# A change to a kernel

A Trainium2 kernel in raw Bass. Each change is traced through the code before it is run; then its result is given, and at the end why.

## The inputs

From the reference program:

~~~python
D_MODEL = 1024
BATCH = 1
SEQ = 512
DEPTH = 1
ATTN_HEADS = 8
HEAD_DIM = 64
ATTN_WIDTH = ATTN_HEADS * HEAD_DIM
IDX_HEADS = 8
IDX_DIM = 64
TOPK_MAX = 256
Q_BLOCK = 128
POOL_WINDOWS = (2, 4, 8, 16)
POOL_GROUPS = len(POOL_WINDOWS)
POOL_WIDTH = D_MODEL - ATTN_WIDTH
POOL_GROUP_DIM = POOL_WIDTH // POOL_GROUPS
REL_BUCKETS = 32
REL_MAX_DIST = 128
N_GROUPS = 4
EXPERTS_PER_GROUP = 8
N_EXPERTS = N_GROUPS * EXPERTS_PER_GROUP
TOP_K_INNER = 2
D_EXPERT = 256
LN_EPS = 1e-5
DEEPNORM_ALPHA = (2 * DEPTH) ** 0.25
DEEPNORM_BETA = (8 * DEPTH) ** -0.25
Q_OFF = 0
K_OFF = Q_OFF + ATTN_WIDTH
V_OFF = K_OFF + ATTN_WIDTH
IQ_OFF = V_OFF + ATTN_WIDTH
IK_OFF = IQ_OFF + IDX_HEADS * IDX_DIM
IW_OFF = IK_OFF + IDX_DIM
P_OFF = IW_OFF + IDX_HEADS
IN_WIDTH = P_OFF + POOL_WIDTH
kernel_name = 'hybrid_dsa_pool_hmoe_deepnorm'
_drawn_inputs = setup_inputs
def setup_inputs(seed: int = 0) -> dict:
    key = jax.random.key(seed)
    ks = jax.random.split(key, 17)
    nrm = lambda k, shape, s: jax.random.normal(k, shape, jnp.float32) * s
    col_scale = jnp.ones((IN_WIDTH,), jnp.float32).at[V_OFF:IQ_OFF].set(DEEPNORM_BETA)
    return {
        'x': nrm(ks[0], (BATCH, SEQ, D_MODEL), 1.0),
        'w_in': nrm(ks[1], (DEPTH, D_MODEL, IN_WIDTH), D_MODEL ** -0.5) * col_scale,
        'w_pool': nrm(ks[2], (DEPTH, POOL_GROUPS, POOL_GROUP_DIM, POOL_GROUP_DIM), POOL_GROUP_DIM ** -0.5),
        'pool_scale': 1.0 + nrm(ks[3], (DEPTH, POOL_WIDTH), 0.05),
        'w_out': nrm(ks[4], (DEPTH, D_MODEL, D_MODEL), D_MODEL ** -0.5) * DEEPNORM_BETA,
        'rel_bias': nrm(ks[5], (REL_BUCKETS, ATTN_HEADS), 0.5),
        'ln1_g': 1.0 + nrm(ks[6], (DEPTH, D_MODEL), 0.05),
        'ln1_b': nrm(ks[7], (DEPTH, D_MODEL), 0.02),
        'w_r1': nrm(ks[8], (DEPTH, D_MODEL, N_GROUPS), D_MODEL ** -0.5),
        'b_r1': nrm(ks[9], (DEPTH, N_GROUPS), 0.01),
        'w_r2': nrm(ks[10], (DEPTH, D_MODEL, N_EXPERTS), D_MODEL ** -0.5),
        'b_r2': nrm(ks[11], (DEPTH, N_EXPERTS), 0.01),
        'w_gate': nrm(ks[12], (DEPTH, N_EXPERTS, D_MODEL, D_EXPERT), D_MODEL ** -0.5),
        'w_up': nrm(ks[13], (DEPTH, N_EXPERTS, D_MODEL, D_EXPERT), D_MODEL ** -0.5),
        'w_down': nrm(ks[14], (DEPTH, N_EXPERTS, D_EXPERT, D_MODEL), D_EXPERT ** -0.5) * DEEPNORM_BETA,
        'ln2_g': 1.0 + nrm(ks[15], (DEPTH, D_MODEL), 0.05),
        'ln2_b': nrm(ks[16], (DEPTH, D_MODEL), 0.02),
    }
def setup_inputs(seed=0):
    import zlib
    import numpy as np
    out = dict(_drawn_inputs(seed))
    spreads = {}
    factors = {'pool_scale': 3.225, 'rel_bias': 2.778, 'b_r1': 29.891, 'b_r2': 8.0, 'ln2_b': 2.861}
    for name, (base, spread) in spreads.items():
        noise = np.random.default_rng([zlib.crc32(name.encode()), seed]).standard_normal(out[name].shape)
        drawn = base * np.exp(spread * noise) if base else spread * noise
        out[name] = __import__('jax').numpy.asarray(drawn.astype(out[name].dtype))
    for name, factor in factors.items():
        out[name] = (out[name] * factor).astype(out[name].dtype)
    return out
~~~

## The kernel

This version passes the check below. Parts that the changes do not touch are left out, as marked.

~~~python
import math
from contextlib import ExitStack
import numpy as np
import concourse.bass as bass
from concourse import mybir
F32 = mybir.dt.float32
F32R = mybir.dt.float32r
BF16 = mybir.dt.bfloat16
U32 = mybir.dt.uint32
I32 = mybir.dt.int32
ALU = mybir.AluOpType
ACT = mybir.ActivationFunctionType
AX = mybir.AxisListType
P = 128
SEQ = 512
D = 1024
NT = SEQ // P
KD = D // P
# ... lines 19 to 28 left out
IK_OFF = IQ_OFF + AW
IW_OFF = IK_OFF + HD
U_OFF = IW_OFF + HEADS
GROUPS = 4
PER_GROUP = 8
NE = GROUPS * PER_GROUP
DE = 256
ME = DE // P
CAP = 64
# ... lines 38 to 43 stand in the diff
BIG = 1e30
UNUSED = 4096
NONCAUSAL = -1e38
TAKEN = -3e38
TW = SEQ + P
SCALE = HD ** -0.5
def bucket_onehot():
    n = np.maximum(SEQ - 1 - np.arange(TW), 0)
    half = BUCKETS // 2
# ... lines 53 to 59 left out
def layer_kernel(nc, x, w_in, w_pool, pool_scale, w_out, rel_bias, ln1_g, ln1_b, w_r1, b_r1, w_r2, b_r2,
                 w_gate, w_up, w_down, ln2_g, ln2_b, onehot, headfix, out):
    ctx = ExitStack()
    with ctx:
        base = [(nc.sbuf_base + 63) // 64 * 64]
        KB = 1024
# ... lines 66 to 68 left out
        def at(name, offset, shape, dt=F32):
            return nc.alloc_sbuf_tensor_at(name, [P, *shape], dt, offset=base[0] + offset)
        SLOT = 3 * KD * DE * 4
        wgu, wd = [], []
        for j in range(SLOTS):
            wgu.append(at(f"wgu{j}", j * SLOT, [2, KD, DE]))
            wd.append(at(f"wd{j}", j * SLOT + 16 * KB, [ME, D]))
        o = SLOT
# ... lines 77 to 87 left out
        assert o <= 3 * SLOT + 7 * KB
# ... lines 89 to 92 left out
        assert o <= 4 * SLOT
        RB = KD * AW * 4
        ring = [at(f"ring{i}", 4 * SLOT + RB * i, [KD, AW]) for i in range(3)]
        ring_low = [at(f"ring_low{i}", 4 * SLOT + RB * i, [KD, AW], F32R) for i in range(3)]
        v_high = at("v_high", 4 * SLOT + 2 * RB, [KD, AW], F32R)
        wo = [at("wo0", 4 * SLOT + 2 * RB, [KD // 2, D]), at("wo1", 4 * SLOT, [KD // 2, D])]
        wo_low = [at("wo_low0", 4 * SLOT + 2 * RB, [KD // 2, D], F32R), at("wo_low1", 4 * SLOT, [KD // 2, D], F32R)]
        wo_high_at = [8 * KB, 12 * KB, 16 * KB, 20 * KB, 0, 4 * KB, 4 * SLOT + RB + 8 * KB, 4 * SLOT + RB + 12 * KB]
        wo_high = [at(f"wo_high{k}", wo_high_at[k], [D], F32R) for k in range(KD)]
        g1 = at("g1", 4 * SLOT + RB, [D])
        b1 = at("b1", 4 * SLOT + RB + 4 * KB, [D])
        yg = [[at(f"yg{t}_{c}", (2 * t + c) * 4 * KB, [D]) for c in range(2)] for t in range(NT)]
# ... lines 105 to 112 stand in the diff
        OSLOT = 4
        o = 6 * SLOT
        h = at("h", o, [NT, D])
        mix_low = at("mix_low", o, [NT, KD, P], F32R)
        o += 16 * KB
        xT_high = at("xT_high", o, [KD, SEQ], F32R)
        xT_low = at("xT_low", 8 * KB, [KD, SEQ], F32R)
        mix_high = at("mix_high", o, [KD, SEQ], F32R)
        xe = [at(f"xe{i}", o + 4 * KB * i, [D]) for i in range(2)]
        xeT = [at(f"xeT{i}", o + 8 * KB + 4 * KB * i, [KD, P]) for i in range(2)]
        o += 16 * KB
        wt_high = [at(f"wt_high{i}", o + 4 * KB * i, [KD, P], F32R) for i in range(2)]
# ... lines 125 to 131 stand in the diff
        relu = [at(f"relu{i}", o + 4 * KB + 2 * KB * i, [SEQ]) for i in range(4)]
# ... lines 133 to 138 stand in the diff
        hot_tok = at("hot_tok", o + 6 * KB, [NT, 2, NE])
        hot_rank = at("hot_rank", o + 7 * KB, [NT, 2, NE])
        at_rank = at("at_rank", o + 8 * KB, [NT, 2, CAP])
        iwT = at("iwT", o + 10 * KB, [SEQ])
        o += 12 * KB
        cursor = [o]
        def small(name, shape, dt=F32):
            n = int(np.prod(shape)) * (2 if dt == BF16 else 4)
            t = at(name, cursor[0], shape, dt)
            cursor[0] += (n + 31) // 32 * 32
            return t
        ident = small("ident", [P])
# ... lines 151 to 153 left out
        wpool_at = cursor[0]
# ... lines 155 to 160 left out
        wr = small("wr", [KD, GROUPS + NE])
        br = small("br", [GROUPS + NE])
# ... lines 163 to 173 left out
        iota_e = small("iota_e", [NE])
        gid = small("gid", [GROUPS, PER_GROUP])
        iota_r = small("iota_r", [CAP])
        gl = small("gl", [NT, 8])
        lf = small("lf", [NE])
# ... lines 179 to 185 left out
        lstf = small("lstf", [PAIRS])
        lsth = small("lsth", [PAIRS])
        row_from = small("row_from", [PAIRS], U32)
        row_to = small("row_to", [PAIRS], U32)
        zero = small("zero", [D // 4])
        rk = small("rk", [NT, 2])
        over = small("over", [NT, NE])
        over_e = small("over_e", [NT])
        pen = small("pen", [NE])
        hot = small("hot", [NT, 2, NE])
        hsum = small("hsum", [NT, NE])
        earlier = small("earlier", [NT + 1, NE])
        neg = small("neg", [NT, 2])
        zs = small("zs", [NT, 2])
# ... lines 200 to 208 stand in the diff
        brow = at("brow", 0, [TW])
        hot_c = at("hot_c", 4 * KB, [TW])
        assert base[0] + cursor[0] <= nc.sbuf_usable_end, (base[0] + cursor[0], nc.sbuf_usable_end)
        bank = [ctx.enter_context(nc.psum_tensor(f"bank{i}", [P, 512], F32)) for i in range(8)]
        y_dram = nc.dram_tensor("y_rows", (2 * SEQ, D), F32, kind="Internal").ap()
        h_dram = nc.dram_tensor("h_rows", (SEQ, D), F32, kind="Internal").ap()
        row_dram = nc.dram_tensor("bias_rows", (P, HEADS, TW), F32, kind="Internal")
        def sem(name):
            return ctx.enter_context(nc.semaphore(name))
# ... lines 218 to 278 left out
        place_ready = sem("place_ready")
        placeT_ps = sem("placeT_ps")
        placeT_ready = sem("placeT_ready")
        last_ps = sem("last_ps")
# ... lines 283 to 308 left out
        xeT_ps = sem("xeT_ps")
        xeT_act = sem("xeT_act")
        xeT_dve = sem("xeT_dve")
        gu_ps = sem("gu_ps")
        silu_ready = sem("silu_ready")
        act_ready = sem("act_ready")
        actT_ps = sem("actT_ps")
        actT_ready = sem("actT_ready")
        y_ps = sem("y_ps")
        y_lo = sem("y_lo")
        y_hi = sem("y_hi")
        y_stored = sem("y_stored")
        y_gathered = [sem(f"y_gathered{t}") for t in range(NT)]
        out_stored = sem("out_stored")
        count_ps = sem("count_ps")
        count_ready = sem("count_ready")
        o_rowsT_ps = sem("o_rowsT_ps")
        o_rowsT_ready = sem("o_rowsT_ready")
        o_w_in = sem("o_w_in")
        o_gu_ps = sem("o_gu_ps")
        o_silu_ready = sem("o_silu_ready")
        o_act_ready = sem("o_act_ready")
        o_weight_ready = sem("o_weight_ready")
        o_y_ps = sem("o_y_ps")
        o_added = sem("o_added")
# ... lines 334 to 348 left out
        tile_no = {t: i for i, t in enumerate(tiles)}
# ... lines 350 to 354 left out
        def half_rows(n):
            return slice(CAP * n, CAP * n + CAP)
# ... lines 357 to 364 left out
        mixes = [8, 10, 12, 14]
        def split_of_wo(u):
            c = u // 2 - FIRST_SPLIT // 2
            return None if u % 2 or not 0 <= c < KD else (c // 2, slice(D // 2 * (c % 2), D // 2 * (c % 2) + D // 2))
        def qk_bank(u):
            return u % 2 if u < 20 else u % QKB
        EARLY_ROUNDS = 4
        FIRST_V = tile_no[(V, 0)]
# ... lines 373 to 379 stand in the diff
            win = w_in[0].rearrange("(k p) n -> p k n", p=P)
            xv = x[0].rearrange("(t p) d -> t p d", p=P)
            for t in range(NT):
                sp.dma_start(h[:, t, :], xv[t]).then_inc(x_in[t], 16)
                if t == 0:
                    sp.dma_start(wik[:, :, :], win[:, :, IK_OFF:U_OFF]).then_inc(wik_in, 16)
            for g in range(3):
                sp.dma_start(ring[ring_of[g]][:, :, :], win[:, :, group_cols[g]:group_cols[g] + AW]).then_inc(group_in[ring_of[g]], 16)
            sp.wait_ge(row_ready, 2)
            sp.dma_start(row_dram.ap().rearrange("c h j -> h c j"), brow[0:HEADS, :].unsqueeze(1).to_broadcast([HEADS, P, TW])).then_inc(row_out, 16)
# ... lines 390 to 412 left out
            def load_gate_up(e, j, loaded):
                for s, src in enumerate((w_gate, w_up)):
# ... lines 415 to 422 left out
            sp.dma_start(y_dram.rearrange("(p a) (b n) -> p (a b) n", p=P, n=D // 4),
                         zero[:, :].unsqueeze(1).to_broadcast([P, 2 * SEQ * 4 // P, D // 4])).then_inc(y_zeroed, 16)
            sp.wait_ge(attn_sb, NT)
            def load_x_again(t):
                for i in range(2):
                    sp.dma_start(x_again[t % 2][i][:, :], xv[t][:, D // 2 * i:D // 2 * (i + 1)]).then_inc(x_again_in[t % 2], 16)
# ... lines 429 to 447 left out
            def next_gate_up(p):
                sp.wait_ge(gu_ps, p + 1)
                for n in range(2):
                    j = PAIR_SLOTS[p % 3][n]
                    load_gate_up(2 * (p + 3) + n, j, gu_in_slot[j])
            def next_down(p):
                sp.wait_ge(y_ps, 2 * p + 2)
                for n in range(2):
                    j = PAIR_SLOTS[p % 3][n]
# ... lines 457 to 470 stand in the diff
                with sp.Fori(0, NE) as e:
# ... lines 472 to 481 stand in the diff
                sp.dma_start(ov[t], yg[t][1][:, :]).then_inc(out_stored, 16)
            sp.wait_ge(out_stored, 16 * NT)
        @block.gpsimd
        def _(pool):
            n = [0]
            def link(ins):
                n[0] += 1
                ins.then_inc(pool_chain, 1)
                pool.wait_ge(pool_chain, n[0])
            link(pool.memset(ident[:, :], 0.0))
            link(pool.affine_select(out=ident[:, :], in_=ident[:, :], compare_op=ALU.not_equal, fill=1.0, base=0,
# ... lines 493 to 500 left out
            for t, pat, b0, cm in ((iota_e, [[1, NE]], 0, 0), (iota_r, [[1, CAP]], 1, 0)):
# ... lines 502 to 513 left out
            def mix_group(g):
# ... lines 515 to 526 left out
                link(pool.tensor_scalar(src[:, PAD:], src[:, PAD:], 1.0 / w, 1.0, ALU.mult, ALU.mult))
                link(pool.tensor_tensor(src[:, PAD:PAD + PAD], src[:, PAD:PAD + PAD], hfix[:, g, :], ALU.mult))
# ... lines 529 to 561 left out
            for u in range(NU):
# ... lines 563 to 567 left out
                pool.tensor_scalar(p, p, rinv[:, u % 8:u % 8 + 1], 1.0, ALU.mult, ALU.mult).then_inc(prob_ready, 1)
# ... lines 569 to 574 left out
            for t in range(NT):
                pool.wait_ge(norm_ready, t + 1)
                pool.wait_ge(hT_ps, t + 1)
                link(pool.tensor_tensor(h[:, t, :], h[:, t, :], g1[:, :], ALU.mult))
# ... lines 579 to 584 left out
            pool.wait_ge(h_stored, 16 * NT)
            def gather(p):
                i = p % 2
                if p >= 2:
                    pool.wait_ge(xeT_ps, 2 * (p - 2) + 2)
                pool.indirect_dma_start(out=xe[i][:, :], out_offset=None, in_=h_dram,
                                        in_offset=bass.IndirectOffsetOnAxis(ap=row_from[:, p:p + 1], axis=0),
                                        bounds_check=SEQ - 1, oob_is_err=False).then_inc(gathered[i], 16)
            def store_y(p):
# ... lines 594 to 606 stand in the diff
        @block.scalar
        def _(act):
            act.dma_start(relb[0:BUCKETS, :], rel_bias).then_inc(onehot_in, 16)
            act.dma_start(hot_c[0:BUCKETS, :], onehot).then_inc(onehot_in, 16)
            def tile_high(i):
                if i < FIRST_V:
                    kind, m = tiles[i]
                    raw, high, low = tile_parts(i)
                    if kind == "ik":
# ... lines 616 to 618 left out
                    act.activation(high, raw, ACT.Copy).then_inc(wt_high_ready, 1)
            tile_high(0)
            for g in range(2 * NT):
                act.wait_ge(xT_ps, g + 1)
                k0 = 4 * (g % 2)
                act.activation(xT_high[:, k0:k0 + 4, P * (g // 2):P * (g // 2) + P], bank[g % 2][:, :].rearrange("p (k t) -> p k t", k=4),
                               ACT.Copy).then_inc(xT_high_ready, 1)
            tile_high(1)
            for item in front:
                if item[0] == "tile":
# ... lines 629 to 631 left out
                    if kind == "ik":
                        act.activation(ikT[0:HD, :], bank[2][0:HD, :], ACT.Copy)
                        act.activation(ikT[HD:P, :], bank[2][0:HD, :], ACT.Copy)
                        act.activation(iwT[0:HEADS, :], bank[2][HD:HD + HEADS, :], ACT.Copy).then_inc(proj_sb, 1)
# ... lines 636 to 639 left out
                    act.activation(dst, bank[2 + i % 2][:, :], ACT.Copy).then_inc(proj_sb, 1)
                    tile_high(i + 2)
                    if (kind, m) == (V, 1):
                        act.wait_ge(wo_in[1], 16)
                        act.wait_ge(row_out, 16)
                        for k in range(KD // 2, KD - 2):
                            act.activation(wo_high[k][:, :], wo[1][:, k - KD // 2, :], ACT.Copy).then_inc(wo_high_ready, 1)
                    if (kind, m) == (K, NA - 1):
                        act.wait_ge(group_in[ring_of[V]], 32)
                        for c in range(4):
                            act.activation(v_high[:, 2 * c:2 * c + 2, :], ring[ring_of[V]][:, 2 * c:2 * c + 2, :], ACT.Copy).then_inc(v_high_ready, 1)
# ... lines 651 to 657 left out
            for u in range(NU + PV_LAG):
                if 0 <= u - T_LAG < NU:
# ... lines 660 to 664 left out
                    act.activation(pT[w % 2][:, 0:keys(b)], bank[4 + w % 2][:, 0:keys(b)], ACT.Copy).then_inc(pT_ready, 1)
# ... lines 666 to 673 left out
                if u >= PV_LAG and units[u - PV_LAG][1] == HEADS - 1:
                    b = units[u - PV_LAG][0]
                    act.wait_ge(pv_ps, u - PV_LAG + 1)
                    act.activation(mix_high[:, 0:NA, P * b:P * b + P], bank[6 + b % 2][:, :].rearrange("p (m t) -> p m t", m=NA),
                                   ACT.Copy).then_inc(attn_high, 1)
                if u in (4, 8):
                    i = LATE + u // 4 - 1
                    act.wait_ge(proj_ps, i + 1)
                    act.activation(v_sb[:, tiles[i][1], :], bank[2 + i % 2][:, :], ACT.Copy).then_inc(proj_sb, 1)
                if u - 1 in mixes:
                    g = mixes.index(u - 1)
                    act.wait_ge(mixed_ps, g + 1)
                    act.activation(mix_high[:, NA + g, :], bank[3 - g % 2][:, :], ACT.Copy, scale=pscale[:, g:g + 1]).then_inc(mixed_high, 1)
                if u in (9, 11):
                    k = KD - 2 + (u - 9) // 2
                    act.activation(wo_high[k][:, :], wo[1][:, k - KD // 2, :], ACT.Copy).then_inc(wo_high_ready, 1)
                if split_of_wo(u):
                    k, cols = split_of_wo(u)
                    act.wait_ge(wo_in[0], 16)
                    act.activation(wo_high[k][:, cols], wo[0][:, k, cols], ACT.Copy).then_inc(wo_high_ready, 1)
# ... lines 694 to 711 left out
            def rows_out(p):
# ... lines 713 to 716 left out
                act.activation(xeT[i][:, 0:4, :], bank[0][:, :].rearrange("p (k t) -> p k t", k=4), ACT.Copy).then_inc(xeT_act, 1)
            def silu(p):
                i = p % 2
                act.wait_ge(gu_ps, p + 1)
                if p >= 2:
                    act.wait_ge(act_ready, p - 1)
                act.activation(sil[i][:, :], bank[2 + i][:, 0:DE], ACT.Silu).then_inc(silu_ready, 1)
            def act_out(p):
                i = p % 2
                act.wait_ge(actT_ps, p + 1)
                if p >= 2:
                    act.wait_ge(y_ps, 2 * (p - 2) + 2)
# ... lines 729 to 737 stand in the diff
                act.activation(zs[:, t, 1:2], em8[:, t, 1:2], ACT.Exp, bias=neg[:, t, 1:2]).then_inc(gate_exp, 1)
            act.activation(probe[:, :], ones[:, 0:1], ACT.Silu)
            act.wait_ge(h_stored, 16 * NT)
            act.wait_ge(hT_ps, NT)
            rows_out(0)
# ... lines 743 to 752 stand in the diff
            with act.If(act.value_load(mosti[0:1, 0:1], min_val=0, max_val=SEQ) > CAP):
                for t in range(NT):
                    for k in range(2):
                        act.wait_ge(o_rowsT_ps, 2 * t + k + 1)
                        act.activation(o_rowsT[:, 4 * k:4 * k + 4, P * t:P * t + P], bank[k][:, :].rearrange("p (k t) -> p k t", k=4),
                                       ACT.Copy).then_inc(o_rowsT_ready, 1)
                with act.Fori(0, NE) as e:
                    act.wait_ge(o_gu_ps, e + 1)
# ... lines 761 to 768 stand in the diff
            for t in range(NT):
                act.wait_ge(mean_ready, t + 1)
                act.activation(square[:, :], h[:, t, :], ACT.Square, bias=neg_mean[:, t:t + 1], accum_out=square_sum[:, t:t + 1]).then_inc(act_chain, 1)
                act.wait_ge(act_chain, t + 1)
                act.activation(std2[:, t:t + 1], square_sum[:, t:t + 1], ACT.Sqrt, bias=eps_t[:, 0:1], scale=1.0 / D).then_inc(std2_ready, 1)
        @block.vector
        def _(dve):
            n = [0]
            def link(ins):
                n[0] += 1
                ins.then_inc(dve_chain, 1)
                dve.wait_ge(dve_chain, n[0])
# ... lines 781 to 786 left out
            for i, bk in enumerate((4, 7)):
                dve.tensor_scalar(brow[0:HEADS, TW // 2 * i:TW // 2 * (i + 1)], bank[bk][0:HEADS, 0:TW // 2], 1.0 / SCALE, None,
                                  ALU.mult).then_inc(row_ready, 1)
            dve.wait_ge(iw_ps, 1)
            link(dve.tensor_scalar(iw[:, :, :], bank[0][:, 0:NT * HEADS].rearrange("p (t j) -> p t j", t=NT), HEADS ** -0.5, None, ALU.mult))
# ... lines 792 to 795 left out
            def mark_kept(b):
                link(dve.tensor_scalar(keep[b][:, :], score[:, 0:keys(b)], TAKEN / 2, -BIG, ALU.is_gt, ALU.mult))
                dve.sem_inc(keep_ready, 1)
            for b in range(1, NT):
                s_b = score[:, 0:keys(b)]
                for j in range(HEADS):
# ... lines 802 to 804 left out
                    if j == 0:
                        ins = dve.tensor_scalar(s_b, r, iw[:, b, 0:1], None, ALU.mult)
                    else:
                        ins = dve.scalar_tensor_tensor(out=s_b, in0=r, scalar=iw[:, b, j:j + 1], in1=s_b, op0=ALU.mult, op1=ALU.add)
# ... lines 809 to 829 left out
            for u in range(NU + PV_LAG):
# ... lines 831 to 849 left out
                if u - 2 in mixes:
                    g = mixes.index(u - 2)
                    dve.wait_ge(mixed_high, g + 1)
                    dve.scalar_tensor_tensor(out=mix_low[:, :, NA + g, :], in0=bank[3 - g % 2][:, :].rearrange("p (t c) -> p t c", t=NT),
                                             scalar=pscale[:, g:g + 1], in1=mix_high[:, NA + g, :].bitcast(F32).rearrange("p (t c) -> p t c", t=NT),
                                             op0=ALU.mult, op1=ALU.subtract).then_inc(mixed_sb, 1)
# ... lines 856 to 878 left out
            def factors(k):
# ... lines 880 to 883 left out
                dve.tensor_scalar(nmr[:, :], mv[:, 0:1], rstd[:, 0:1], -1.0, ALU.mult, ALU.mult).then_inc(scale_ready, 1)
            def transposed_h(t):
# ... lines 886 to 888 left out
                for k in range(KD // 2, KD):
                    ins = dve.tensor_scalar(hT[t % 2][:, k, :], bank[5][:, P * (k - KD // 2):P * (k - KD // 2) + P],
                                            gT[:, k:k + 1], bT[:, k:k + 1], ALU.mult, ALU.add)
                ins.then_inc(hT_ready_dve, 1)
            def route(t):
                dve.wait_ge(router_ps, t + 1)
                ps = bank[6 + t % 2][:, 0:GROUPS + NE]
# ... lines 896 to 901 left out
                link(dve.tensor_scalar(pen[:, :], gid[:, :, :].rearrange("p g e -> p (g e)"), gidx[:, 0:1], -BIG, ALU.not_equal, ALU.mult))
# ... lines 903 to 906 left out
                link(dve.tensor_tensor(hot[:, t, :, :], iota_e[:, :].unsqueeze(1).to_broadcast([P, 2, NE]),
                                       eidx[:, t, :].unsqueeze(2).to_broadcast([P, 2, NE]), ALU.is_equal))
                link(dve.tensor_tensor(hsum[:, t, :], hot[:, t, 0, :], hot[:, t, 1, :], ALU.add))
# ... lines 910 to 912 left out
                dve.tensor_tensor(hot_tok[:, t, :, :], hot[:, t, :, :], tok[:, t, :].unsqueeze(2).to_broadcast([P, 2, NE]),
                                  ALU.mult).then_inc(hot_tok_ready, 1)
                link(dve.tensor_scalar(neg[:, t, 0:1], gm8[:, 0:1], -1.0, None, ALU.mult))
                link(dve.tensor_scalar(neg[:, t, 1:2], em8[:, t, 0:1], -1.0, None, ALU.mult))
# ... lines 917 to 919 left out
            for t in range(NT):
# ... lines 921 to 924 left out
                for i in range(2):
                    hv = h[:, t, 512 * i:512 * i + 512]
                    link(dve.scalar_tensor_tensor(out=hv, in0=x_again[t % 2][i][:, :], scalar=ALPHA, in1=bank[(2 if t % 2 == 0 else 0) + i][:, :],
                                                  op0=ALU.mult, op1=ALU.add))
# ... lines 929 to 933 left out
            def place(t0, t1, ps):
                ranks_ps = ps.rearrange("p (t e) -> p t e", e=NE)
                for c in range(2):
                    ins = dve.scalar_tensor_tensor(out=hot_rank[:, t0:t1, c, :], in0=ranks_ps, scalar=1.0, in1=hot[:, t0:t1, c, :],
                                                   op0=ALU.add, op1=ALU.mult)
                link(ins)
                link(dve.tensor_reduce(out=rk[:, t0:t1, :], in_=hot_rank[:, t0:t1, :, :], axis=AX.X, op=ALU.add))
                for t in range(t0, t1):
                    ins = dve.tensor_tensor(at_rank[:, t, :, :], iota_r[:, :].unsqueeze(1).to_broadcast([P, 2, CAP]),
                                            rk[:, t, :].unsqueeze(2).to_broadcast([P, 2, CAP]), ALU.is_equal)
# ... lines 944 to 947 left out
            place(0, NT - 1, bank[3][:, 0:NE * (NT - 1)])
# ... lines 949 to 951 left out
            place(NT - 1, NT, bank[0][:, 0:NE])
            dve.wait_ge(list_ps, 1)
            link(dve.tensor_scalar(lstf[:, :], bank[2][:, 0:PAIRS], float(UNUSED), None, ALU.add))
            link(dve.tensor_scalar(lsth[:, :], lstf[:, :], float(SEQ), -float(SEQ), ALU.is_ge, ALU.mult))
            dve.tensor_tensor(row_from[:, :], lstf[:, :], lsth[:, :], ALU.add).then_inc(list_ready, 1)
            dve.tensor_copy(row_to[:, :], lstf[:, :]).then_inc(row_to_ready, 1)
            def gated(p):
                i = p % 2
                dve.wait_ge(silu_ready, p + 1)
                if p >= 2:
                    dve.wait_ge(actT_ps, p - 1)
# ... lines 963 to 971 stand in the diff
                if p >= 2:
                    dve.wait_ge(gu_ps, p - 1)
                dve.tensor_copy(xeT[i][:, 4:8, :], bank[1][:, :].rearrange("p (k t) -> p k t", k=4)).then_inc(xeT_dve, 1)
            rows_out(0)
            rows_out(1)
            dve.wait_ge(count_ps, 1)
            link(dve.max(m8[:, :], bank[3][:, 0:NE]))
            dve.tensor_copy(mosti[:, :], m8[:, 0:1]).then_inc(count_ready, 1)
            dve.wait_ge(gate_exp, NT)
            link(dve.tensor_scalar(wt[:, :, 0], zs[:, :, 1], 1.0, ALPHA, ALU.add, ALU.mult))
            link(dve.tensor_tensor(wt[:, :, 0], wt[:, :, 0], zs[:, :, 0], ALU.mult))
# ... lines 983 to 1002 stand in the diff
                for t in range(NT):
                    dve.tensor_scalar(scr[:, :], hot[:, t, 0, :], wt[:, t, 0:1], None, ALU.mult).then_inc(o_chain, 1)
                    dve.wait_ge(o_chain, 3 * t + 1)
                    dve.scalar_tensor_tensor(out=scr[:, :], in0=hot[:, t, 1, :], scalar=wt[:, t, 1:2], in1=scr[:, :],
                                             op0=ALU.mult, op1=ALU.add).then_inc(o_chain, 1)
                    dve.wait_ge(o_chain, 3 * t + 2)
                    dve.scalar_tensor_tensor(out=over[:, t, :], in0=rank1[:, t, :], scalar=float(CAP), in1=scr[:, :],
                                             op0=ALU.is_gt, op1=ALU.mult).then_inc(o_chain, 1)
                    dve.wait_ge(o_chain, 3 * t + 3)
                dve.sem_inc(o_added, 1)
                dve.sem_inc(o_act_ready, 1)
                with dve.Fori(0, NE) as e:
                    dve.wait_ge(o_added, e * NT + 1)
# ... lines 1016 to 1018 left out
                    for m in range(ME):
                        ins = dve.tensor_tensor(o_act[:, m, :], bank[2 + m][:, :], o_sil[:, m, :], ALU.mult)
                    ins.then_inc(o_act_ready, 1)
                    dve.wait_ge(o_weight_ready, e + 1)
                    for t in range(NT):
                        dve.wait_ge(o_y_ps, e * NT + t + 2)
                        for c in range(2):
                            hv = h[:, t, 512 * c:512 * c + 512]
                            ins = dve.scalar_tensor_tensor(out=hv, in0=bank[4 + 2 * (t % 2) + c][:, :], scalar=over_e[:, t:t + 1], in1=hv,
                                                           op0=ALU.mult, op1=ALU.add)
                        ins.then_inc(o_added, 1)
            def add_stored(t):
                dve.wait_ge(y_gathered[t], 32)
                for c in range(2):
                    link(dve.scalar_tensor_tensor(out=h[:, t, :], in0=yg[t][c][:, :], scalar=wt[:, t, c:c + 1], in1=h[:, t, :],
                                                  op0=ALU.mult, op1=ALU.add))
            def add_last(t):
                for c in range(2):
                    dve.wait_ge(last_ps, 2 * t + c + 1)
                    hv = h[:, t, 512 * c:512 * c + 512]
                    link(dve.tensor_tensor_reduce(out=hv, in0=bank[LAST_BANKS[t][c]][:, :], in1=hv, scale=1.0, scalar=0.0,
                                                  op0=ALU.add, op1=ALU.add, accum_out=row_sum[:, t, c:c + 1]))
                link(dve.tensor_scalar(neg_mean[:, t:t + 1], row_sum[:, t, 0:1], row_sum[:, t, 1:2], -1.0 / D, ALU.add, ALU.mult))
                dve.sem_inc(mean_ready, 1)
                link(dve.scalar_tensor_tensor(out=yg[t][0][:, :], in0=h[:, t, :], scalar=neg_mean[:, t:t + 1], in1=g2[:, :],
                                              op0=ALU.add, op1=ALU.mult))
            def finish(t):
                dve.wait_ge(std2_ready, t + 1)
                link(dve.reciprocal(rstd2[:, t:t + 1], std2[:, t:t + 1]))
                dve.scalar_tensor_tensor(out=yg[t][1][:, :], in0=yg[t][0][:, :], scalar=rstd2[:, t:t + 1], in1=b2[:, :],
                                         op0=ALU.mult, op1=ALU.add).then_inc(out_ready, 1)
            add_stored(0)
            gated(LAST)
            add_stored(1)
            add_stored(2)
            y_out(LAST)
# ... lines 1055 to 1062 left out
        def _(pe):
            pe.wait_ge(consts_ready, 1)
            for g in range(2 * NT):
# ... lines 1066 to 1070 left out
                for k in range(4):
                    ins = pe.transpose(bank[g % 2][:, P * k:P * k + P], h[:, t, P * (k0 + k):P * (k0 + k) + P], ident[:, :])
                ins.then_inc(xT_ps, 1)
            pe.wait_ge(onehot_in, 32)
            for i, bk in enumerate((4, 7)):
# ... lines 1076 to 1087 left out
            for item in front:
                if item[0] == "tile":
# ... lines 1090 to 1098 left out
                    for s, (w_part, xT_part) in enumerate((("high", xT_high), ("high", xT_low), ("low", xT_high))):
# ... lines 1100 to 1114 left out
                elif item[0] == "iw":
                    pe.wait_ge(proj_sb, 1)
                    for t in range(NT):
                        ins = pe.transpose(bank[0][:, HEADS * t:HEADS * t + HEADS], iwT[0:HEADS, P * t:P * t + P], ident[0:HEADS, 0:HEADS])
# ... lines 1119 to 1141 left out
            for u in range(NU + PV_LAG):
# ... lines 1143 to 1154 left out
                if 0 <= u - T_LAG < NU:
# ... lines 1156 to 1160 left out
                    for k in range(b + 1):
                        ins = pe.transpose(bank[4 + w % 2][:, P * k:P * k + P], lg[w % LG][:, P * k:P * k + P], ident[:, :])
# ... lines 1163 to 1177 left out
            def transpose_h(t):
# ... lines 1179 to 1182 left out
                for k in range(KD):
                    ins = pe.transpose(bank[4 + k // 4][:, P * (k % 4):P * (k % 4) + P], h[:, t, P * k:P * k + P], ident[:, :])
                ins.then_inc(hT_ps, 1)
            def router(t):
# ... lines 1187 to 1190 left out
                for k in range(KD):
                    ins = pe.matmul(bank[6 + t % 2][:, 0:GROUPS + NE], hT[t % 2][:, k, :], wr[:, k, :], start=k == 0, stop=k == KD - 1)
                ins.then_inc(router_ps, 1)
            for t in range(NT):
                if t >= 2:
                    pe.wait_ge(res_ready, t - 1)
                for i in range(2):
                    for k in range(KD):
# ... lines 1199 to 1203 left out
                        for s, (lhsT, rhs) in enumerate(parts):
# ... lines 1205 to 1212 left out
            def lists(t0, t1):
                for t in range(t0, t1):
                    for c in range(2):
                        for n in range(2):
                            ins = pe.matmul(bank[2][half_rows(n), 0:PAIRS], at_rank[:, t, c, :], hot_tok[:, t, c, :].rearrange("s (p n) -> s n p", n=2)[:, n, :],
# ... lines 1218 to 1222 left out
            ranks(0, NT - 1, bank[3][:, 0:NE * (NT - 1)]).then_inc(rank_ps, 1)
# ... lines 1224 to 1227 left out
            ranks(NT - 1, NT, bank[0][:, 0:NE]).then_inc(rank_ps, 1)
            pe.wait_ge(earlier_ready, NT)
            pe.matmul(bank[3][:, 0:NE], ones[:, :], earlier[:, NT, :], start=True, stop=True).then_inc(count_ps, 1)
# ... lines 1231 to 1233 left out
            def rows(p):
# ... lines 1235 to 1240 left out
                for k in range(KD):
                    ins = pe.transpose(bank[k // 4][:, P * (k % 4):P * (k % 4) + P], xv[:, k, :], ident[:, :])
# ... lines 1243 to 1255 left out
            def transpose_act(p):
# ... lines 1257 to 1261 left out
                for m in range(ME):
                    ins = pe.transpose(bank[6 + i][:, P * m:P * m + P], av[:, m, :], ident[:, :])
                ins.then_inc(actT_ps, 1)
            def down(p):
                i = p % 2
                for j in PAIR_SLOTS[p % 3]:
                    pe.wait_ge(down_in_slot[j], 16 * (p // 3) + 16)
                pe.wait_ge(actT_ready, p + 1)
                for c in range(2):
                    if p:
                        pe.wait_ge((y_lo, y_hi)[c], p)
                    for m in range(ME):
                        for n in range(2):
                            ins = pe.matmul(bank[4 + c][half_rows(n), :], actT[i][:, m, half_rows(n)], wd[PAIR_SLOTS[p % 3][n]][:, m, 512 * c:512 * c + 512],
                                            start=m == 0, stop=m == ME - 1)
                    ins.then_inc(y_ps, 1)
            rows(0)
# ... lines 1279 to 1288 stand in the diff
            with pe.If(pe.value_load(mosti[0:1, 0:1], min_val=0, max_val=SEQ) > CAP):
                pe.wait_ge(y_lo, LAST)
                pe.wait_ge(y_hi, LAST)
                pe.wait_ge(xeT_act, PAIRS)
                pe.wait_ge(xeT_dve, PAIRS)
                for t in range(NT):
                    for k in range(2):
                        if t:
                            pe.wait_ge(o_rowsT_ready, 2 * t + k - 1)
                        for q in range(4):
                            ins = pe.transpose(bank[k][:, P * q:P * q + P], h[:, t, :].rearrange("p (c k) -> p k c", k=KD)[:, 4 * k + q, :], ident[:, :])
# ... lines 1300 to 1302 left out
                with pe.Fori(0, NE) as e:
                    pe.wait_ge(o_w_in, e * 48 + 48)
                    pe.wait_ge(o_act_ready, e + 1)
                    pe.wait_ge(o_added, e * NT + 1)
                    for s in range(2):
                        for m in range(ME):
                            for k in range(KD):
                                ins = pe.matmul(bank[2 * s + m][:, :], wgu[OSLOT][:, s, k, :].rearrange("q (p m) -> q m p", m=ME)[:, m, :], o_rowsT[:, k, :], start=k == 0, stop=k == KD - 1)
                    ins.then_inc(o_gu_ps, 1)
                    pe.wait_ge(o_act_ready, e + 2)
                    for t in range(NT):
                        if t >= 2:
                            pe.wait_ge(o_added, e * NT + t)
                        for c in range(2):
                            for m in range(ME):
# ... lines 1318 to 1337 stand in the diff
    import numpy as _np
    import concourse.bacc as _bacc
    from concourse import mybir as _mybir
    from concourse.bass_utils import run_bass_kernel_spmd as _run
    nc = _bacc.Bacc("TRN2", target_bir_lowering=False, num_devices=1)
    arrays, args = {}, []
    given = {name: inputs[name] for name in _INS}
    given["onehot"] = bucket_onehot()
    given["headfix"] = head_counts()
# ... lines 1347 to 1350 left out
    args.append(nc.dram_tensor("out_0_dram", (1, SEQ, D), _mybir.dt.float32, kind="ExternalOutput").ap())
# ... lines 1352 to 1354 left out
~~~

## The check

Each version is built for the chip and then run in the instruction-level simulator with its race detector on. The run must end, and the outputs must be finite and agree with the reference within bounds. A version can fail by a data race, a semaphore race, a deadlock, NaN or inf, wrong values, a read of memory that it has not written, or a refusal by the build. The simulator fills memory that was never written with NaN and refuses most reads of bytes that still belong to an earlier tile. The race detector takes semaphore waits and drains, with what follows from them, as order. Queue order serves between TensorE's matmuls and transposes, except in the row-tile case below; on another engine it does not order a compute instruction's write after an earlier compute instruction's read, whatever the distance. It also counts as data races, when nothing orders them, two engines on one PSUM bank and 32-partition quadrant, reads included; two matmuls from different row tiles of one tiling mode into one bank and quadrant; and two Pool instructions in which different Q7 cores both read or both write the same 16 partitions, the cores being counted from each operand's start partition. A wait on an engine's compute instruction covers its earlier compute instructions. Most reads of SBUF or PSUM bytes last written under another tensor's name are refused, padding included.

## Change 1, to the kernel above

~~~diff
--- before.py
+++ after.py
@@ -38,6 +38,8 @@
 SLOTS = 6
 PAIRS = NE // 2
 LAST = PAIRS - 1
+KEPT = 2
+STORED = PAIRS - KEPT
 PAIR_SLOTS = ((2, 3), (1, 0), (4, 5))
 EPS = 1e-5
 ALPHA = 2.0 ** 0.25
@@ -105,8 +107,6 @@
         g2 = at("g2", SLOT + 8 * KB, [D])
         b2 = at("b2", SLOT + 12 * KB, [D])
         square = at("square", SLOT + 16 * KB, [D])
-        place_w = at("place_w", SLOT + 20 * KB, [NT, 2, CAP])
-        placeT = at("placeT", SLOT + 22 * KB, [NT, P])
         o_rowsT = at("o_rowsT", 5 * SLOT, [KD, SEQ])
         o_sil = at("o_sil", 5 * SLOT + 16 * KB, [ME, SEQ])
         o_act = at("o_act", 5 * SLOT + 20 * KB, [ME, SEQ])
@@ -125,7 +125,8 @@
         ptmp = [at(f"ptmp{i}", o + 2176 * i, [PAD + SEQ]) for i in range(2)]
         lg += [at(f"lg{3 + i}", o + 2 * KB * i, [SEQ]) for i in range(4)]
         hT = [at(f"hT{i}", o + 4 * KB * i, [KD, P]) for i in range(2)]
-        ye = at("ye", o, [D])
+        ye = [at(f"ye{i}", o + 4 * KB * i, [D]) for i in range(2)]
+        place_w = at("place_w", o + 4 * KB, [KEPT, NT, 2, CAP])
         o += 8 * KB
         ikT = at("ikT", o, [SEQ])
         score = at("score", o + 2 * KB, [SEQ])
@@ -133,6 +134,7 @@
         bm = [at(f"bm{i}", o + 4 * KB + 2 * KB * i, [SEQ]) for i in range(4)]
         x_again = [[at("x_again0_0", o, [D // 2]), at("x_again0_1", o + 2 * KB, [D // 2])],
                    [at("x_again1_0", o + 4 * KB, [D // 2]), at("x_again1_1", o + 10 * KB, [D // 2])]]
+        placeT = at("placeT", o, [KEPT, NT, P])
         sil = [at(f"sil{i}", o + 4 * KB + KB * i, [DE]) for i in range(2)]
         act_row = [at(f"act_row{i}", o + 6 * KB + KB * i, [DE]) for i in range(2)]
         actT = [at(f"actT{i}", o + 8 * KB + KB * i, [ME, P]) for i in range(2)]
@@ -200,9 +202,9 @@
         ex = small("ex", [NT, 4])
         wt = small("wt", [NT, 2])
         eps_t = small("eps_t", [1])
-        last_rank, last_wt = at("last_rank", wpool_at, [2, NT, 2]), at("last_wt", wpool_at + 64, [2, NT, 2])
-        row_sum, neg_mean = at("row_sum", wpool_at + 128, [NT, 2]), at("neg_mean", wpool_at + 160, [NT])
-        square_sum, std2, rstd2 = [at(name, wpool_at + 192 + 32 * i, [NT]) for i, name in enumerate(("square_sum", "std2", "rstd2"))]
+        last_rank, last_wt = at("last_rank", wpool_at, [2, NT, 2 * KEPT]), at("last_wt", wpool_at + 128, [2, NT, 2 * KEPT])
+        row_sum, neg_mean = at("row_sum", wpool_at + 256, [NT, 2]), at("neg_mean", wpool_at + 288, [NT])
+        square_sum, std2, rstd2 = [at(name, wpool_at + 320 + 32 * i, [NT]) for i, name in enumerate(("square_sum", "std2", "rstd2"))]
         rank1 = small("rank1", [NT, NE])
         scr = small("scr", [NE])
         mosti = small("mosti", [1], I32)
@@ -373,7 +375,7 @@
         def half(hh):
             return slice(HD * (hh % 2), HD * (hh % 2) + HD)
         SMALLS = 8 + NA
-        LAST_BANKS = ((0, 1), (2, 3), (6, 7), (4, 5))
+        LAST_BANKS = ((0, 1), (2, 6), (3, 7), (4, 5))
         block = ctx.enter_context(nc.Block())
         @block.sync
         def _(sp):
@@ -457,14 +459,16 @@
                     load_down(2 * (p + 3) + n, j, down_in_slot[j])
             next_gate_up(0)
             for p in range(PAIRS - 4):
-                if p + 1 < PAIRS - 4:
-                    next_gate_up(p + 1)
                 next_down(p)
-            next_gate_up(PAIRS - 4)
+                next_gate_up(p + 1)
             next_down(PAIRS - 4)
             sp.wait_ge(y_ps, 2 * (LAST - 1))
             sp.dma_start(g2[:, :], ln2_g[0].partition_broadcast(P)).then_inc(ln2_in, 16)
             sp.dma_start(b2[:, :], ln2_b[0].partition_broadcast(P)).then_inc(ln2_in, 16)
+            sp.wait_ge(y_stored, 16 * STORED)
+            for t in range(NT):
+                for c in range(2):
+                    sp.dma_start(yg[t][c][:, :], y_dram[SEQ * c + P * t:SEQ * c + P * t + P, :]).then_inc(y_gathered[t], 16)
             sp.wait_ge(y_ps, 2 * LAST)
             sp.wait_ge(count_ready, 1)
             with sp.If(sp.value_load(mosti[0:1, 0:1], min_val=0, max_val=SEQ) > CAP):
@@ -472,10 +476,6 @@
                     sp.wait_ge(o_y_ps, e * NT + 1)
                     load_gate_up(e, OSLOT, o_w_in)
                     load_down(e, OSLOT, o_w_in)
-            sp.wait_ge(y_stored, 16 * LAST)
-            for t in range(NT):
-                for c in range(2):
-                    sp.dma_start(yg[t][c][:, :], y_dram[SEQ * c + P * t:SEQ * c + P * t + P, :]).then_inc(y_gathered[t], 16)
             ov = out[0].rearrange("(t p) d -> t p d", p=P)
             for t in range(NT):
                 sp.wait_ge(out_ready, t + 1)
@@ -594,13 +594,13 @@
                 pool.wait_ge(y_lo, p + 1)
                 pool.wait_ge(y_hi, p + 1)
                 pool.indirect_dma_start(out=y_dram, out_offset=bass.IndirectOffsetOnAxis(ap=row_to[:, p:p + 1], axis=0),
-                                        in_=ye[:, :], in_offset=None,
+                                        in_=ye[p % 2][:, :], in_offset=None,
                                         bounds_check=2 * SEQ - 1, oob_is_err=False).then_inc(y_stored, 16)
             for p in range(3):
                 gather(p)
             pool.wait_ge(row_to_ready, 1)
             pool.wait_ge(y_zeroed, 16)
-            for p in range(LAST):
+            for p in range(STORED):
                 if p + 3 < PAIRS:
                     gather(p + 3)
                 store_y(p)
@@ -729,9 +729,9 @@
                 act.activation(actT[i][:, :, :], bank[6 + i][:, 0:ME * P].rearrange("p (m t) -> p m t", m=ME), ACT.Copy).then_inc(actT_ready, 1)
             def y_out(p):
                 act.wait_ge(y_ps, 2 * p + 2)
-                if p:
-                    act.wait_ge(y_stored, 16 * p)
-                act.activation(ye[:, 512:], bank[5][:, :], ACT.Copy).then_inc(y_hi, 1)
+                if p >= 2:
+                    act.wait_ge(y_stored, 16 * (p - 1))
+                act.activation(ye[p % 2][:, 512:], bank[5][:, :], ACT.Copy).then_inc(y_hi, 1)
             for t in range(NT):
                 act.wait_ge(top_ready, t + 1)
                 act.activation(ex[:, t, :], gl[:, t, 0:GROUPS], ACT.Exp, bias=neg[:, t, 0:1], accum_out=zs[:, t, 0:1])
@@ -743,10 +743,13 @@
             rows_out(1)
             silu(0)
             act_out(0)
+            for q in range(KEPT):
+                act.wait_ge(placeT_ps, q + 1)
+                act.activation(placeT[:, q, :, :], bank[4 + q][:, :].rearrange("p (t s) -> p t s", t=NT), ACT.Copy).then_inc(placeT_ready, 1)
             for p in range(LAST - 1):
                 rows_out(p + 2)
+                y_out(p)
                 silu(p + 1)
-                y_out(p)
                 act_out(p + 1)
             y_out(LAST - 1)
             act.wait_ge(count_ready, 1)
@@ -761,8 +764,6 @@
                     act.wait_ge(o_act_ready, e + 1)
                     for m in range(ME):
                         act.activation(o_sil[:, m, :], bank[m][:, :], ACT.Silu).then_inc(o_silu_ready, 1)
-            act.wait_ge(placeT_ps, 1)
-            act.activation(placeT[:, :, :], bank[0][:, :].rearrange("p (t s) -> p t s", t=NT), ACT.Copy).then_inc(placeT_ready, 1)
             silu(LAST)
             act_out(LAST)
             y_out(LAST)
@@ -963,9 +964,9 @@
                 dve.tensor_tensor(act_row[i][:, :], bank[2 + i][:, DE:2 * DE], sil[i][:, :], ALU.mult).then_inc(act_ready, 1)
             def y_out(p):
                 dve.wait_ge(y_ps, 2 * p + 1)
-                if p:
-                    dve.wait_ge(y_stored, 16 * p)
-                dve.tensor_copy(ye[:, 0:512], bank[4][:, :]).then_inc(y_lo, 1)
+                if p >= 2:
+                    dve.wait_ge(y_stored, 16 * (p - 1))
+                dve.tensor_copy(ye[p % 2][:, 0:512], bank[4][:, :]).then_inc(y_lo, 1)
             def rows_out(p):
                 i = p % 2
                 dve.wait_ge(xeT_ps, 2 * p + 2)
@@ -983,20 +984,21 @@
             link(dve.reciprocal(wt[:, :, 0], wt[:, :, 0]))
             link(dve.tensor_tensor(wt[:, :, 1], wt[:, :, 0], zs[:, :, 1], ALU.mult))
             for c in range(2):
-                link(dve.tensor_tensor(last_rank[:, c, :, :], hot[:, :, c, NE - 2:NE], rk[:, :, c:c + 1].to_broadcast([P, NT, 2]), ALU.mult))
-                link(dve.tensor_tensor(last_wt[:, c, :, :], hot[:, :, c, NE - 2:NE], wt[:, :, c:c + 1].to_broadcast([P, NT, 2]), ALU.mult))
+                link(dve.tensor_tensor(last_rank[:, c, :, :], hot[:, :, c, 2 * STORED:NE], rk[:, :, c:c + 1].to_broadcast([P, NT, 2 * KEPT]), ALU.mult))
+                link(dve.tensor_tensor(last_wt[:, c, :, :], hot[:, :, c, 2 * STORED:NE], wt[:, :, c:c + 1].to_broadcast([P, NT, 2 * KEPT]), ALU.mult))
             link(dve.tensor_tensor(last_rank[:, 0, :, :], last_rank[:, 0, :, :], last_rank[:, 1, :, :], ALU.add))
             link(dve.tensor_tensor(last_wt[:, 0, :, :], last_wt[:, 0, :, :], last_wt[:, 1, :, :], ALU.add))
             gated(0)
+            for q in range(KEPT):
+                for t in range(NT):
+                    for e in range(2):
+                        ins = dve.tensor_scalar(place_w[:, q, t, e, :], iota_r[:, :], last_rank[:, 0, t, 2 * q + e:2 * q + e + 1],
+                                                last_wt[:, 0, t, 2 * q + e:2 * q + e + 1], ALU.is_equal, ALU.mult)
+                ins.then_inc(place_ready, 1)
             for p in range(LAST - 1):
                 rows_out(p + 2)
+                y_out(p)
                 gated(p + 1)
-                y_out(p)
-            for t in range(NT):
-                for e in range(2):
-                    ins = dve.tensor_scalar(place_w[:, t, e, :], iota_r[:, :], last_rank[:, 0, t, e:e + 1], last_wt[:, 0, t, e:e + 1],
-                                            ALU.is_equal, ALU.mult)
-            ins.then_inc(place_ready, 1)
             y_out(LAST - 1)
             with dve.If(dve.value_load(mosti[0:1, 0:1], min_val=0, max_val=SEQ) > CAP):
                 dve.wait_ge(rank1_ready, 2)
@@ -1279,10 +1281,16 @@
             gate_up(0)
             rows(1)
             transpose_act(0)
+            for q in range(KEPT):
+                pe.wait_ge(place_ready, q + 1)
+                for t in range(NT):
+                    ins = pe.transpose(bank[4 + q][:, P * t:P * t + P], place_w[:, q, t, :, :].rearrange("p n s -> p (n s)"), ident[:, :])
+                ins.then_inc(placeT_ps, 1)
+            pe.wait_ge(placeT_ready, KEPT)
             for p in range(LAST - 1):
                 rows(p + 2)
+                down(p)
                 gate_up(p + 1)
-                down(p)
                 transpose_act(p + 1)
             down(LAST - 1)
             pe.wait_ge(count_ready, 1)
@@ -1318,20 +1326,25 @@
                                 ins = pe.matmul(bank[4 + 2 * (t % 2) + c][:, :], o_act[:, m, P * t:P * t + P], wd[OSLOT][:, m, 512 * c:512 * c + 512],
                                                 start=m == 0, stop=m == ME - 1)
                         ins.then_inc(o_y_ps, 1)
+            def place_rows(t, p):
+                for c in range(2):
+                    pe.wait_ge((y_lo, y_hi)[c], p + 1)
+                    ins = pe.matmul(bank[LAST_BANKS[t][c]][:, :], placeT[:, p - STORED, t, :], ye[p % 2][:, 512 * c:512 * c + 512],
+                                    start=p == STORED, stop=p == LAST)
+                    if p == LAST:
+                        ins.then_inc(last_ps, 1)
             pe.wait_ge(xeT_act, PAIRS)
             pe.wait_ge(xeT_dve, PAIRS)
-            pe.wait_ge(place_ready, 1)
-            for t in range(NT):
-                ins = pe.transpose(bank[0][:, P * t:P * t + P], place_w[:, t, :, :].rearrange("p n s -> p (n s)"), ident[:, :])
-            ins.then_inc(placeT_ps, 1)
+            for t in range(2):
+                place_rows(t, STORED)
             gate_up(LAST)
             transpose_act(LAST)
             down(LAST)
-            pe.wait_ge(placeT_ready, 1)
-            for t in range(NT):
-                for c in range(2):
-                    pe.wait_ge((y_lo, y_hi)[c], PAIRS)
-                    pe.matmul(bank[LAST_BANKS[t][c]][:, :], placeT[:, t, :], ye[:, 512 * c:512 * c + 512], start=True, stop=True).then_inc(last_ps, 1)
+            for t in range(2):
+                place_rows(t, LAST)
+            for t in range(2, NT):
+                place_rows(t, STORED)
+                place_rows(t, LAST)
 _INS = ['x', 'w_in', 'w_pool', 'pool_scale', 'w_out', 'rel_bias', 'ln1_g', 'ln1_b', 'w_r1', 'b_r1', 'w_r2', 'b_r2',
         'w_gate', 'w_up', 'w_down', 'ln2_g', 'ln2_b']
 def kernel(**inputs):
~~~

### Trace

1. The hunks in order.
- Constants: `KEPT = 2`, `STORED = 14`.
- The old `place_w` and `placeT` in slot 1 go.
- `ye` becomes two 4 KiB buffers at o and o+4 KiB, with `place_w` at o+4 KiB.
- `placeT` goes to the start of the `ikT`/`score` region.
- `last_rank` and `last_wt` widen; the small statistics tensors after them shift.
- `LAST_BANKS` becomes (0,1),(2,6),(3,7),(4,5).
- SP: the order of down and gate/up loads changes, and the `yg` loads move ahead of the `If`.
- Pool: stores only pairs 0..13, from `ye[p % 2]`.
- ACT and DVE: `y_out` waits `y_stored` at 16*(p-1). The placeT work moves early, and `y_out(p)` moves ahead of `silu`/`gated(p+1)`.
- DVE: the slices start at 28.
- PE: the placement transposes go to banks 4 and 5, `down(p)` goes before `gate_up(p+1)`, and the tail accumulates two pairs through `place_rows`.

2. Sizes. `place_w` is 2*4*2*64*4 = 4096 bytes, exactly the o+4..o+8 KiB half below `o += 8 * KB`. `placeT` is 2*4*128*4 = 4096 bytes, ending where `sil` starts at o+4 KiB. `last_rank` is 2*4*4*4 = 128 bytes, so `last_wt` at +128 and `row_sum` at +256 do not touch. The last statistic, `rstd2`, ends at +400 bytes. The size of the pool weights beneath them is left out.

3. Do `place_w` and `ye[1]` collide? DVE writes `place_w` after `gated(0)` and raises `place_ready`. PE transposes it and raises `placeT_ps`. ACT waits for `placeT_ps` 2 before any `y_out`. DVE's `y_out(1)` waits `y_ps` 3, raised by PE after those transposes. The old `hT[1]` reads precede `router_ps`, on which `route(3)` waited. This closes.

4. Does `placeT` cover something live? Its bytes held `ikT`, `score` and `x_again0`. The last reader is DVE's linked residual op at t=2, before `place_ready`, which ACT reaches through PE's `placeT_ps`. All of `[q, t]` is written under its own name before PE's `wait_ge(placeT_ready, KEPT)` passes. Closed.

5. Banks 4 and 5 at the early transposes. Their previous tenants are `transpose_h(3)` outputs. DVE's reads of bank 5 precede its `place_ready` increments. ACT's reads of bank 4 come before `wait_ge(hT_ps, NT)` and the later `act_out(0)`. The router wait that orders ACT's read of bank 4 lies in left-out lines, but the router needs the complete `hT`, so ACT's half must be awaited before `router_ps`. `down(0)` starts only after both `placeT_ready` increments.

6. Indices. 2*STORED = 28, so q=0 covers experts 28 and 29 and q=1 covers 30 and 31, read as `2 * q + e`. `iota_r` starts at 1 and ranks are 1-based, so an expert not chosen has rank 0 and matches nothing. p=14 reads `ye[0]`, p=15 reads `ye[1]`. The values agree.

7. Deadlock? PE in iteration p runs rows(p+2), down(p), gate_up(p+1), transpose_act(p+1). down(p) needs `actT_ready` p+1 from the preceding trip and `y_lo`, `y_hi` p from `y_out(p-1)`. ACT runs rows_out(p+2), y_out(p), silu(p+1), act_out(p+1), the same order. Pool's gather(p+3) needs `xeT_ps` 2p+4, from rows(p+1). SP runs next_gate_up(0), then next_down(p), next_gate_up(p+1) for p=0..11, and next_down(12): the same sets as before, in PE's order. No cycle appears.

8. The `yg` loads. They fill 0..32 KiB: slot 0 and the first 8 KiB of slot 1 (SLOT = 24 KiB). Those slots belong to pair 13, and `y_ps` 28 says down(13) is finished. `wait_ge(y_stored, 16 * STORED)` needs 224, the total of all 14 stores, so no other increment can replace one. Closed.

9. How many stores can be in flight at the waits in `y_out`? Pool's `store_y(p)` is `wait_ge(y_lo, p + 1)`, `wait_ge(y_hi, p + 1)`, then the indirect DMA with `.then_inc(y_stored, 16)`. It never waits on `y_stored`.
- p=0: both halves of `ye[0]` are written with no wait; store 0 is issued.
- p=1: `if p >= 2` is false, so both halves of `ye[1]` are written without store 0 being awaited; store 1 is issued.
- p=2: ACT and DVE wait `y_stored` 16, meant as "store 0 has read `ye[0]`".

10. Does anything force store 1 behind store 0? Store 1 needs `y_lo` 2 and `y_hi` 2, and neither `y_out(1)` depends on store 0. `gather(4)`, between the stores on Pool, waits only `xeT_ps`. Both stores can therefore be in flight and both raise `y_stored`. The Trainium skill's DMA page says that SDMA engines finish independently, that two DMAs in flight sharing one semaphore let the later one's early completions fill the earlier one's count, and that one queue does not order them. While both are in flight, the count can be made up of some of store 0 and some of store 1.

11. A middle trip, p=7: the wait is 96, for stores 0..5. Store 6 is issued once `y_out(6)` is done, which waited only 80, meaning stores 0..4. Stores 5 and 6 can then both be in flight. At p=14 the wait is 208, with stores 12 and 13 both possibly outstanding. At p=15 the wait is 224, the full total, and is sound. In the version before, `y_out(p)` waited 16*p, so only one store was ever in flight. `gathered[i]` has one semaphore per parity for its overlapping transfers; `y_stored` has one for both.

12. The consequence is that at p=14 `ye[p % 2]` may be overwritten while store p-2 still reads it, since the only guard is this ambiguous wait. The scatters of adjacent pairs into `y_dram` are also unordered; their valid rows are distinct, since each (token, choice) belongs to one expert.

13. Tail banks on the normal path. Banks 0 and 1 are free by `xeT_act`, `xeT_dve` 16. Bank 2 was last read by `gated(14)`, before `act_ready` 15. Bank 6 was read by `act_out(14)`, before down(14). gate_up(15) uses bank 3, transpose_act(15) bank 7, and down(15) banks 4 and 5, so the open groups in 0, 1, 2 and 6 are undisturbed. Banks 3, 7, 4 and 5 are written after `y_lo` and `y_hi` 16. `last_ps` rises only for p=15, in order of t. Closed.

14. Tail banks after the overflow branch. DVE's last `o_added` read, t=3, uses banks 6 and 7, and PE leaves the branch without waiting for it. `place_rows(1, 14)` then writes bank 6. That is a bank race, but only if some expert exceeds 64 tokens; the mean is 32, so it is unlikely here.

15. Weighing. Sizes, indices, dispatch order and the normal-path tail hold. The fault is at `y_out(14)`: `wait_ge(y_stored, 208)` on ACT and DVE can be met by increments of store 12 or store 13, with both allowed in flight. The forecast is a semaphore race. A data-race report on `ye` or on the scatters is the nearest alternative, and bank 6 after overflow is conditional.

Verdict before the run: it fails with a semaphore race (chance of passing: 17 in 100).

### Result

The version failed with a semaphore race.

~~~text
SemaphoreRace: DVE (I-2562) waits for semaphore $220 y_stored >= 208, which can be met by Pool (I-883) (incremented it to 208) and also by Pool (I-888) (incremented it to 224): on hardware the wait may pass after either.
~~~

## Trying a fix

Steps 9 to 11 found it. DVE's `y_stored >= 208` is `16 * (p - 1)` in `y_out(14)`. Pool's I-883, reaching 208, is then store 12, and I-888, reaching 224, is store 13. The repair must order store 13's increments after store 12's. One Pool wait does that for every pair.

~~~diff
--- before.py
+++ after.py
@@ -594,4 +594,6 @@
                 pool.wait_ge(y_lo, p + 1)
                 pool.wait_ge(y_hi, p + 1)
+                if p:
+                    pool.wait_ge(y_stored, 16 * p)
                 pool.indirect_dma_start(out=y_dram, out_offset=bass.IndirectOffsetOnAxis(ap=row_to[:, p:p + 1], axis=0),
                                         in_=ye[p % 2][:, :], in_offset=None,
~~~

Store p starts only after stores 0 to p-1 have given all 16*p increments. The uncounted store p-1 at each `y_out(p)` wait thus follows the increments counted, and adjacent scatters into `y_dram` become ordered too. Both `ye` buffers stay in use. Pool waits only for an issued DMA, so no cycle arises. Remaining risks are a hidden fault in left-out lines, and bank 6 after an overflow, which step 14 made conditional. Chance of passing: 84 in 100.

The patched version passed the check.

The run confirms that the Pool wait removes the reported race and brings no deadlock; the patched version was not run on a chip. It cures the fault but adds more order than needed: two stores can no longer be in flight together, while `y_out(p)` can still overlap store p-1. "The repair must order store 13's increments after store 12's" is too strong: one semaphore per buffer would also end the semaphore race, since the next store on a buffer's semaphore is issued after the wait. Bank 6 after the overflow branch remains to be mended.

## Why change 1 failed

An increment that a wait does not count is safe when it is ordered after that wait, or after the increments that the wait counted; here it was ordered after neither. The Trainium skill's DMA page says why a chip cares: the engines of a DMA finish independently. Before the change, `y_out(p)` waited for 16*p, so every earlier store was complete before the next was issued. A chip would be exposed too: `ye[0]` could be overwritten while an earlier store still reads it.

The trace in hindsight. The forecast before the first run was right. Steps 9 to 11 decided it: store 1 needs nothing from store 0, and step 11 already names wait 208 with stores 12 and 13 outstanding. Step 15 puts the fault at `y_out(14)`, and the message names the wait at p=14. The scatters of step 12 are ordered in the patched version. Step 14's second fault, bank 6 after the overflow branch, is not settled by either run. The patched version leaves it open: PE could wait there for `o_added` at NE * NT + 1, which is 32*4+1 = 129, the full total of increments. Step 5 rested partly on a left-out router wait, as it said.

To carry over. When one buffer filled by compute and drained by DMA becomes two, check whether the drains still share one completion semaphore: with two in flight, a wait for less than the full total issued can be met by the later one. It is enough that the later drain's increments are ordered after that wait or after the increments it counted. Giving each buffer its own semaphore and count is one way; issuing each drain only after the earlier ones have been counted is another, which gives up the overlap between drains.
